# A change to a kernel

A Trainium2 kernel in raw Bass. Each change is traced through the code before it is run; then its result is given, and at the end why.

## The inputs

From the reference program:

~~~python
D_MODEL = 1024
BATCH = 1
SEQ = 256
DEPTH = 1
CTX_LEN = 256
GRID_W = 64
D_MIX = D_MODEL
RW_WIDTH = D_MIX // 2
RW_HEAD = 64
RW_HEADS = RW_WIDTH // RW_HEAD
DECAY_LORA = 64
AAA_LORA = 64
MLA_WIDTH = D_MIX - RW_WIDTH
MLA_HEADS = 8
QK_NOPE = 64
QK_ROPE = 32
QK_DIM = QK_NOPE + QK_ROPE
V_HEAD = MLA_WIDTH // MLA_HEADS
Q_LORA = 384
KV_LORA = 256
AXIS_DIM = QK_ROPE // 2
ROPE_THETA = 10000.0
Q_BLOCK = 128
NORM_EPS = 1e-6
LNX_EPS = 64e-5
ATTN_SCALE = QK_DIM ** -0.5
N_SHIFT = 3 * RW_WIDTH + 2 * DECAY_LORA + 2 * AAA_LORA
MLA_LAT = Q_LORA + KV_LORA + QK_ROPE
D_IN = N_SHIFT + RW_WIDTH + MLA_LAT + MLA_WIDTH
SPLITS = (N_SHIFT, N_SHIFT + RW_WIDTH, N_SHIFT + RW_WIDTH + MLA_LAT)
DEPTH_2 = 2
CHUNK = 64
SSM_WIDTH = D_MODEL // 4
SSM_GROUP = 16
SSM_GROUPS = SSM_WIDTH // SSM_GROUP
SSM_STATE = 64
GMLP_WIDTH = D_MODEL // 4
GMLP_HEADS = 4
GMLP_HEAD_DIM = GMLP_WIDTH // GMLP_HEADS
GMLP_WINDOW = 128
DIFF_WIDTH = D_MODEL // 2
DIFF_HEADS = 4
CONV_WIDTH = 3
def setup_inputs(seed=0):
    out = dict(first_inputs(seed))
    for name, value in second_inputs(seed + 1).items():
        if name != "x":
            out[name + "_2"] = value
    return out
def setup_inputs(seed=0):
    import zlib
    import numpy as np
    out = dict(_drawn_inputs(seed))
    spreads = {}
    factors = {'rw_w2': 8.0,
     'rw_a0': 7.277,
     'rw_kk': 5.737,
     'rw_ka': 6.059,
     'rw_lnx_g': 4.962,
     'rw_lnx_b': 8.0,
     'mla_q_norm_g': 8.0,
     'mla_kv_norm_g': 8.0,
     'mla_w_uq': 2.908,
     'ssm_a_re_2': 64.0,
     'ssm_a_im_2': 29.216,
     'ssm_log_dt_2': 29.504,
     'ssm_b_re_2': 40.856,
     'ssm_b_im_2': 43.128,
     'ssm_c_re_2': 40.608,
     'ssm_c_im_2': 41.2,
     'ssm_b_glu_2': 43.393,
     'gmlp_v_g_2': 5.746,
     'gmlp_b_s_2': 5.228,
     'q_norm_g_2': 4.509,
     'k_norm_g_2': 4.938,
     'subln_g_2': 4.937,
     'ffn_norm_g_2': 3.231,
     'conv_b_2': 3.173}
    for name, (base, spread) in spreads.items():
        noise = np.random.default_rng([zlib.crc32(name.encode()), seed]).standard_normal(out[name].shape)
        drawn = base * np.exp(spread * noise) if base else spread * noise
        out[name] = jnp.asarray(drawn.astype(out[name].dtype))
    for name, factor in factors.items():
        out[name] = (out[name] * factor).astype(out[name].dtype)
    return out
~~~

## The kernel

This version passes the check below. Parts that the changes do not touch are left out, as marked.

~~~python
from contextlib import ExitStack
from itertools import count as count_from
import math
import numpy as np
import concourse.bass as bass
from concourse import mybir
ALU = mybir.AluOpType
ACT = mybir.ActivationFunctionType
F32 = mybir.dt.float32
AX_X = mybir.AxisListType.X
MUL, ADD, SUB, MAX, POW = ALU.mult, ALU.add, ALU.subtract, ALU.max, ALU.pow
P = 128
D = 1024
SEQ = 256
KD = D // P
RW, HEAD, HEADS = 512, 64, 8
RB = RW // P
# ... lines 18 to 22 left out
EPS = 1e-6
DECAY = math.exp(-0.5)
DEPTH = 2
SSM, GROUPS, STATE = 256, 16, 64
ST = GROUPS * STATE // P
D_FF = 2816
FB = D_FF // P
PAIRS = 2
UP_TILES = FB // PAIRS
DOWN_K = 4
# ... lines 33 to 41 left out
COLS_1, COLS_2A, COLS_2B = {}, {}, {}
for table, rows in ((COLS_1, (("norm_g", 8), ("mu_prev", 14), ("mu_next", 14), ("w0", 8), ("a0", 8), ("kk", 4), ("ka", 4),
                              ("rk", 4), ("lnx_g", 4), ("lnx_b", 4), ("q_g", 3), ("kv_g", 2), ("ada_b", 24))),
                    (COLS_2A, (("conv01", 88), ("attn_g", 8), ("ffn_g", 8), ("ssm_d", 2), ("b_glu", 2), ("v_g", 2), ("sub_g", 1))),
                    (COLS_2B, (("conv2", 44), ("conv_b", 44), ("a_re", 8), ("a_im", 8)))):
    at = 0
    for name, n in rows:
        table[name] = at
        at += n
# ... lines 51 to 69 stand in the diff
    put("up_incl", (i[:, None] <= i[None, :]).astype(np.float32))
    put("lo_strict", (i[:, None] > i[None, :]).astype(np.float32))
    put("lo_incl", (i[:, None] >= i[None, :]).astype(np.float32))
    put("ident64", np.tile(np.eye(64), (2, 1)))
    put("quad_par", ((i[:, None] // 32) % 2 == np.arange(2)[None, :]).astype(np.float32))
    tok = np.arange(SEQ)
# ... lines 76 to 83 left out
    put("time", np.tile(np.arange(256, dtype=np.float32), (P, 1)))
# ... lines 85 to 95 left out
def weight_tiles(w):
    tiles = []
    def add(name, src, k, cols):
        s = src.rearrange("(k p) n -> p k n", p=P)
        half = (k + 1) // 2
# ... lines 101 to 115 left out
    for l in range(DEPTH):
# ... lines 117 to 120 left out
        for n in range(UP_TILES):
            parts = []
            for half in range(2):
                c0 = half * D_FF + n * PAIRS * P
# ... lines 125 to 131 left out
PROJ = [[("w", 0, 0, 128, 512), ("a", 0, 128, 128, 512), ("g", 0, 256, 128, 256), ("g", 1, 384, 128, 256)],
# ... lines 133 to 139 left out
SHIFTED = [(k, i) for tile in PROJ for k, i, *_ in tile if k in MU_BLOCK]
GATES = [(k, i) for tile in PROJ for k, i, *_ in tile if k in ("g", "gm")]
LATENTS = [(k, i) for tile in PROJ for k, i, *_ in tile if k in ("cq", "ckv", "kr")]
US = {key: n + 1 for n, key in enumerate(SHIFTED)}
# ... lines 144 to 150 stand in the diff
 sine ssq ssq_a ssq_f t64_diag t_inv tables u_theta us var_1 var_a var_f vec_step vg_n vg_rstd vg_var weights_used
 x1 x_again x_in xs xs_a y_cubic y_gelu y_half y_hat y_rstd y_tanh y_var z_f""".split()
def build(nc, w, consts, out):
    tiles = weight_tiles(w)
    index = {name: n for n, (name, _) in enumerate(tiles)}
# ... lines 156 to 164 left out
    with ExitStack() as ctx:
        def sb(name, shape, dt=F32):
            return ctx.enter_context(nc.sbuf_tensor(name, shape, dt))
        con = sb("con", [P, N_CONST])
        ring = sb("ring", [P, RING_1 * SLOT])
        xc = sb("xc", [P, 4, D])
        mixT = sb("mixT", [P, 8, SEQ])
        prm = sb("prm", [P, 104])
        prm2 = sb("prm2", [P, 432])
        small = sb("small", [P, 512])
        NW = 30600
        work = sb("work", [P, NW])
        def take_work(at, *shape):
            n = int(np.prod(shape))
            assert at + n <= NW, (at, n)
            v = work[:, at:at + n]
            if len(shape) > 1:
                names = "abcd"[:len(shape)]
                v = v.rearrange(f"p ({' '.join(names)}) -> p {' '.join(names)}", **{k: m for k, m in zip(names, shape)})
            return v
        def C(name, n=P, rows=P):
            return con[0:rows, CONST[name]:CONST[name] + n]
# ... lines 187 to 190 left out
        S = {n: ctx.enter_context(nc.semaphore(n)) for n in SEMAPHORES}
# ... lines 192 to 196 left out
        def turn(key, pool="short"):
            first, n = (0, 6) if pool == "short" else (6, 2)
            b, use = first + turns[pool] % n, turns[pool] // n
            turns[pool] += 1
            assert key not in place, key
            place[key] = (b, use + 1)
            return bank_free[b], use
        def bank_of(key):
            return bank[place[key][0]]
        def filling(key):
            return bank_full[place[key][0]], 1
        def when_full(key):
            return bank_full[place[key][0]], place[key][1]
        def emptying(key):
            return bank_free[place[key][0]], 1
        def when_empty(key):
            return bank_free[place[key][0]], place[key][1]
# ... lines 214 to 218 left out
        kk = take_work(1024, RB, 512)
# ... lines 220 to 231 left out
        mod_rows = take_work(A0, 2 * D)
        kT = take_work(A0, HEADS, 512)
        gm = take_work(A0 + 4096, RB, SEQ)
        B0 = A0 + 5120
        hT = take_work(B0, KD, 512)
        junk = take_work(B0, D)
        xs = take_work(B0 + 4096, 4, D)
        sqk = take_work(B0 + 4096, RB, 512)
        rn = take_work(28040, 512)
# ... lines 241 to 246 stand in the diff
        U0 = A0 + 11776
        vm = take_work(B0, 4, 512)
        qT = take_work(A0 + 7168, HEADS, SEQ)
# ... lines 250 to 255 left out
        gate_rows = take_work(28552, D)
# ... lines 257 to 326 left out
        def shift_dest(key):
            kind, i = key
# ... lines 329 to 341 left out
        def _(pe):
            mm, tr = nc.tensor.matmul, nc.tensor.transpose
            ident = C("ident")
            used, partly = [0], [0]
            def weights(name, *shape):
# ... lines 347 to 350 left out
                v = slot(n)[:, 0:int(np.prod(shape))]
                return v.rearrange("p (k n) -> p k n", k=shape[0])
            def weights_done(key=None, ins=None):
                if ins is not None:
# ... lines 355 to 401 stand in the diff
                b = bank_of(("hT", k))
# ... lines 403 to 410 stand in the diff
                for kind, i, off, rows, toks in blocks:
# ... lines 412 to 420 stand in the diff
            for c, (sq, blocks, t) in enumerate([(sq_q, 3, 0), (sq_q, 3, 1)] + [(sq_kv, 2, t) for t in range(4)]):
                for k in range(blocks):
                    ins = mm(b[:, c:c + 1], sq[:, k, P * t:P * t + P], C("ones", 1), start=(k == 0), stop=(k == blocks - 1))
# ... lines 424 to 436 left out
            modulation_rows(4)
            modulation_rows(5)
            pe.wait_ge(S["us"], US[("v", 3)])
            for t in range(4):
                pe.wait_ge(*turn(("vtok", t)))
                b = bank_of(("vtok", t))
# ... lines 443 to 449 stand in the diff
                    pe.wait_ge(*turn(("q", t, j)))
                    b = bank_of(("q", t, j))
                    for k in range(3):
                        ins = mm(b[:, 0:e - a], lat_q[:, k, P * t:P * t + P], wt[:, k, a:e], start=(k == 0), stop=(k == 2))
                    ins.then_inc(*filling(("q", t, j)))
            weights_done(("q", 1, 1))
            wt = weights("ukv", 2, 1024)
# ... lines 457 to 471 left out
            for k in range(RB):
                pe.wait_ge(*turn(("kk_x", k)))
                b = bank_of(("kk_x", k))
                mm(b[:, :], C("expand", 512, 8)[:, P * k:P * k + P], rn[0:8, :], start=True, stop=True).then_inc(*filling(("kk_x", k)))
# ... lines 476 to 787 left out
            def project_out(l, name, tag):
                for j in range(2):
                    wt = weights((name, j) if l is None else (name, l, j), KD, 512)
# ... lines 791 to 803 left out
            for l in range(DEPTH):
# ... lines 805 to 816 left out
                wt = weights(("in2", l, 0), KD, 512)
# ... lines 818 to 969 left out
                for n in range(UP_TILES):
                    wt = weights(("up", l, n), 2 * KD, 256)
# ... lines 972 to 986 left out
                for n in range(DOWN_TILES):
                    rows = min(DOWN_K, FB - n * DOWN_K)
                    wt = weights(("down", l, n), rows, 1024)
                    for q in range(rows):
                        k = DOWN_K * n + q
                        pe.wait_ge(S["act_T"], FB * l + k + 1)
# ... lines 993 to 1002 left out
        @block.scalar
        def _(act):
            A = nc.scalar
# ... lines 1006 to 1048 stand in the diff
            sq_done = 0
            for blocks in PROJ:
                for kind, i, off, rows_, toks in blocks:
                    key = (kind, i)
                    act.wait_ge(*when_full(key))
                    b = bank_of(key)
                    if kind in MU_BLOCK:
# ... lines 1056 to 1059 left out
                        src = b[:, 0:toks].rearrange("p (s n) -> p s n", s=segs)
                        A.activation(ubuf[:, shifted % 2, 0:segs, 1:SEQ + 1], src, ACT.Copy)
                        A.activation(shift_dest(key), b[:, 0:toks], ACT.Identity, scale=small[:, 72 + m:73 + m]).then_inc(*emptying(key))
# ... lines 1063 to 1066 left out
                    elif kind in ("g", "gm"):
                        if gated >= 2:
                            act.wait_ge(*when_empty(GATES[gated - 2]))
                        A.activation(gtmp[:, gated % 2, :], b[:, 0:SEQ], ACT.Tanh, scale=0.5).then_inc(S["g_tanh"], 1)
                        gated += 1
                    elif kind == "kr":
                        A.activation(krT[0:32, :], b[0:32, :], ACT.Copy).then_inc(*emptying(key))
# ... lines 1074 to 1077 left out
                    if kind == "v":
                        act.wait_ge(S["kkf"], i + 1)
                        A.activation(sqk[:, i, :], kk[:, i, :], ACT.Square).then_inc(S["kk_sq"], 1)
            for t in range(4):
                act.wait_ge(*when_full(("vtok", t)))
                b = bank_of(("vtok", t))
                A.activation(vtok[:, t, :], b[:, :], ACT.Copy).then_inc(*emptying(("vtok", t)))
            act.wait_ge(S["rstd_lat"], 1)
            for t in range(2):
                for j, (a, e) in enumerate(((0, 480), (480, 768))):
                    act.wait_ge(*when_full(("q", t, j)))
                    b = bank_of(("q", t, j))
                    A.activation(qtok[:, t, a:e], b[:, 0:e - a], ACT.Copy, scale=small[:, 126 + t:127 + t]).then_inc(*emptying(("q", t, j)))
            for t in range(4):
                for j in range(2):
                    act.wait_ge(*when_full(("kv", t, j)))
                    b = bank_of(("kv", t, j))
                    src = b[:, :].rearrange("p (h n) -> p h n", h=4)
                    r = small[:, 128 + t:129 + t]
                    A.activation(vm[:, t, SEQ * j:SEQ * j + SEQ].rearrange("p (h n) -> p h n", h=4), src[:, :, 64:128], ACT.Copy, scale=r)
                    A.activation(ktok[:, t, :].rearrange("p (h n) -> p h n", h=8)[:, 4 * j:4 * j + 4, 0:64], src[:, :, 0:64], ACT.Copy, scale=r).then_inc(*emptying(("kv", t, j)))
# ... lines 1099 to 1103 left out
            for i in range(N + 1):
                if i < N:
# ... lines 1106 to 1109 left out
                    A.activation(prob[:, q, :], b[:, :], ACT.Exp, bias=small[:, 167 + q:168 + q], scale=ATTN_SCALE,
                                       accum_out=small[:, 170 + q:171 + q]).then_inc(*emptying(("s", i)))
# ... lines 1112 to 1246 left out
            for l in range(DEPTH):
# ... lines 1248 to 1319 left out
                def score_weights(n):
# ... lines 1321 to 1325 left out
                    for a, h in enumerate(heads):
                        q = 8 * t + 4 * c + h
                        ins = A.activation(probs[t][:, h, c, :], b[:, keys * a:keys * a + keys], ACT.Exp,
                                           bias=small[:, 16 + q:17 + q], scale=0.125, accum_out=small[:, 32 + q:33 + q])
                    ins.then_inc(*emptying(("ds", l, n)))
                def take_weights(n):
# ... lines 1332 to 1334 left out
                    A.activation(wT2[:, n, :], b[:, :], ACT.Copy).then_inc(*emptying(key))
# ... lines 1336 to 1341 left out
                for j in range(2):
                    act.wait_ge(*when_full(("doT", l, j)))
                    b = bank_of(("doT", l, j))
                    A.activation(mixT[:, 4 + 2 * j:6 + 2 * j, :].rearrange("p a b -> p (a b)"), b[:, :], ACT.Copy, scale=small[:, 366:367]).then_inc(*emptying(("doT", l, j)))
# ... lines 1346 to 1350 left out
                def gelu_part(m):
                    act.wait_ge(S["gelu_in"], FB * l + m + 1)
                    A.activation(ge[:, m % 2, 1, :], ge[:, m % 2, 0, :], ACT.Tanh, scale=GELU_C).then_inc(S["gelu_tanh"], 1)
                for m in range(FB):
                    act.wait_ge(*when_full(("up", l, m)))
                    b = bank_of(("up", l, m))
                    if m >= 2:
                        act.wait_ge(S["act_T"], FB * l + m - 1)
                    A.activation(hp[:, m % 2, :, 2:SEQ + 2], b[:, :].rearrange("p (a n) -> p a n", a=2), ACT.Copy)
                    for half in range(2):
                        ins = A.activation(cv[:, m % 2, half, :], b[:, SEQ * half:SEQ * half + SEQ], ACT.Identity, scale=k2(l, "conv2", 1, FB * half + m),
                                           bias=k2(l, "conv_b", 1, FB * half + m))
# ... lines 1363 to 1367 left out
        def _(vec):
            V = nc.vector
            TS, TT, STT, TC = V.tensor_scalar, V.tensor_tensor, V.scalar_tensor_tensor, V.tensor_copy
            def per(v, n, count):
                return v.rearrange("p (c o) -> p c o", o=1).to_broadcast([P, count, n])
            def rep(v, count):
                return v.rearrange("p (o n) -> p o n", o=1).to_broadcast([P, count, v.shape[1]])
            vec.wait_ge(S["c_tanh"], 1)
# ... lines 1376 to 1397 stand in the diff
            vec.wait_ge(S["vec_step"], next(vec_steps))
            TS(small[:, 88:104], col("w0", 16), 0.5, None, MUL).then_inc(S["vec_step"], 1)
            vec.wait_ge(S["vec_step"], next(vec_steps))
# ... lines 1401 to 1411 stand in the diff
                TT(small[:, 32 + 8 * j:40 + 8 * j], b[:, j, 0:8], col("ada_b", 8), ADD).then_inc(S["vec_step"], 1)
                vec.wait_ge(S["vec_step"], next(vec_steps))
                ins = TT(small[:, 16 + 8 * j:24 + 8 * j], b[:, j, 8:16], col("ada_b", 8, 8), ADD)
            ins.then_inc(*emptying("mod"))
            vec.wait_ge(*when_empty("mod"))
            STT(out=small[:, 16:24], in0=small[:, 16:24], scalar=1.0, in1=col("norm_g", 8), op0=ADD, op1=MUL).then_inc(S["vec_step"], 1)
            vec.wait_ge(S["vec_step"], next(vec_steps))
            ins = STT(out=small[:, 24:32], in0=small[:, 24:32], scalar=1.0, in1=col("norm_g", 8), op0=ADD, op1=MUL)
# ... lines 1420 to 1431 stand in the diff
                    key = (kind, i)
                    if kind in MU_BLOCK:
                        m, segs = MU_BLOCK[kind] + i, toks // SEQ
                        vec.wait_ge(*when_empty(key))
                        dst = shift_dest(key)[:, 0:toks].rearrange("p (s n) -> p s n", s=segs)
                        u = ubuf[:, shifted % 2, 0:segs, :]
                        STT(out=dst, in0=u[:, :, 0:SEQ], scalar=col("mu_prev", 1, m), in1=dst, op0=MUL, op1=ADD).then_inc(S["vec_step"], 1)
                        vec.wait_ge(S["vec_step"], next(vec_steps))
                        STT(out=dst, in0=u[:, :, 2:SEQ + 2], scalar=col("mu_next", 1, m), in1=dst, op0=MUL, op1=ADD).then_inc(S["us"], 1)
                        shifted += 1
                        if kind == "k":
                            vec.wait_ge(S["us"], US[key])
                            TS(kk[:, i, :], kb[:, i, :], col("kk", 1, i), None, MUL).then_inc(S["kkf"], 1)
                    elif kind in ("g", "gm"):
                        vec.wait_ge(*when_full(key))
                        b = bank_of(key)
# ... lines 1448 to 1453 stand in the diff
            vec.wait_ge(S["vec_step"], next(vec_steps))
            TS(small[:, 122:126], b[:, 2:6], 1.0 / KV_LORA, EPS, MUL, ADD).then_inc(*emptying("lat_ssq"))
            def rotate(v, t):
                n = v.shape[1]
                v = v.rearrange("p h (a f n) -> p h a f n", a=2, f=2)
                cs, sn = (C(name, 32)[:, 16 * t:16 * t + 16].rearrange("p (o a n) -> p o a n", o=1, a=2).to_broadcast([P, n, 2, 8]) for name in ("cos_ax", "sin_ax"))
# ... lines 1460 to 1473 left out
            TC(krt, b[:, 0:128].rearrange("p (t n) -> p t n", t=4)).then_inc(*emptying("krt"))
            vec.wait_ge(*when_empty("krt"))
            for t in range(2):
                rotate(krt[:, t:t + 1, :], t).then_inc(S["vec_step"], 1)
                vec.wait_ge(S["vec_step"], next(vec_steps))
# ... lines 1479 to 1486 stand in the diff
            for t in range(4):
                TC(ktok[:, t, :].rearrange("p (h n) -> p h n", h=8)[:, :, 64:96], krt[:, t:t + 1, :].to_broadcast([P, 8, 32])).then_inc(S["k_tok"], 1)
            for t in range(2):
# ... lines 1490 to 1494 left out
            TC(rn[0:8, :], b[0:8, :]).then_inc(*emptying("rn_T"))
            for k in range(RB):
                vec.wait_ge(*when_full(("kk_x", k)))
                b = bank_of(("kk_x", k))
                TT(kk[:, k, :], kk[:, k, :], b[:, :], MUL).then_inc(*emptying(("kk_x", k)))
            for j in range(4):
                vec.wait_ge(*when_full(("qT", j)))
                b = bank_of(("qT", j))
                TC(qT[0:QK, 2 * j:2 * j + 2, :].rearrange("p a b -> p (a b)"), b[0:QK, :]).then_inc(*emptying(("qT", j)))
            for h in range(1, HEADS, 2):
                vec.wait_ge(*when_full(("kT", h)))
                b = bank_of(("kT", h))
                TC(kT[0:QK, h, :], b[0:QK, :]).then_inc(*emptying(("kT", h)))
            N = 2 * HEADS
            def take_o(k):
                vec.wait_ge(*when_full(("o", k)))
                b = bank_of(("o", k))
                STT(out=mixT[:, 4 + k, :], in0=b[:, 0:SEQ], scalar=0.5, in1=gm[:, k, :], op0=MUL, op1=MUL).then_inc(*emptying(("o", k)))
# ... lines 1513 to 1529 left out
            def masked(dst, key, mask):
                vec.wait_ge(*when_full(key))
                b = bank_of(key)
                TT(dst, b[:, :].rearrange("p (a b) -> p a b", a=4), rep(C(mask), 4), MUL).then_inc(*emptying(key))
# ... lines 1534 to 1538 left out
                    ins = V.tensor_tensor_scan(LL[:, k, :], C("ones"), thw[:, k, :], 0.0, MUL, ADD)
# ... lines 1540 to 1600 left out
            def turn_blocks(n):
                if n % 2:
# ... lines 1603 to 1606 left out
                    for q in range(4):
                        rows = slice(32 * q, 32 * q + 32)
                        ins = V.transpose(sq_c[rows, :].rearrange("p (t n) -> p n t", t=32)[:, first_instance(n):first_instance(n) + 8, :], nt_sb[rows, :, rows])
                    ins.then_inc(S["block_T"], 1)
            def invert(p):
# ... lines 1612 to 1624 left out
                for b in (2, 4, 8, 16):
# ... lines 1626 to 1628 left out
                    rows = b if b < 16 else 4
# ... lines 1630 to 1916 left out
            for l in range(DEPTH):
# ... lines 1918 to 2112 left out
                def gate_part(m):
                    vec.wait_ge(S["gelu_tanh"], FB * l + m + 1)
                    p = m % 2
                    STT(out=ge[:, p, 1, :], in0=ge[:, p, 1, :], scalar=1.0, in1=cv[:, p, 0, :], op0=ADD, op1=MUL).then_inc(S["vec_step"], 1)
                    vec.wait_ge(S["vec_step"], next(vec_steps))
                    STT(out=actT[:, m, :], in0=ge[:, p, 1, :], scalar=0.5, in1=cv[:, p, 1, :], op0=MUL, op1=MUL).then_inc(S["act_T"], 1)
# ... lines 2119 to 2143 left out
                    vec.wait_ge(*when_empty(("down", l, q)))
        @block.gpsimd
        def _(pool):
            G = nc.gpsimd
# ... lines 2148 to 2156 stand in the diff
            rsqrt(small[:, 126:132], small[:, 120:126]).then_inc(S["rstd_lat"], 1)
            pool.wait_ge(*when_empty("kk_len"))
            rsqrt(small[:, 256:288], small[:, 256:288]).then_inc(S["kk_rn"], 1)
            off_steps = count_from(1)
            for n in range(8):
# ... lines 2162 to 2164 left out
                if d == 0:
                    if n == 4:
                        pool.wait_ge(*when_empty(("corner", 0)))
                    for q in range(4):
                        rows = slice(32 * q, 32 * q + 32)
                        G.tensor_copy(sq_c[rows, :].rearrange("p (t n) -> p n t", t=32)[:, first_instance(n):first_instance(n) + 8, :], nt_sb[rows, :, rows]).then_inc(S["off_step"], 1)
                        pool.wait_ge(S["off_step"], next(off_steps))
                for half in range(2):
                    lo, hi = 64 * half + 32 * d, 64 * half + 32 * (1 - d)
                    G.tensor_copy(offs[p][lo:lo + 32, il, :, 0:32], nt_sb[lo:lo + 32, :, hi:hi + 32]).then_inc(S["off_step"], 1)
                    pool.wait_ge(S["off_step"], next(off_steps))
                lo, hi = 64 * d, 64 * (1 - d)
                G.tensor_copy(offs[p][lo:lo + 64, il, :, 32:96], nt_sb[lo:lo + 64, :, hi:hi + 64]).then_inc(S["off_made"], 1)
# ... lines 2178 to 2181 left out
            G.memset(small[:, 383:384], 0.0).then_inc(S["y_rstd"], 1)
            def raw_angles(l):
                pool.wait_ge(S["u_theta"], l + 1)
                G.tensor_tensor(ang, small[:, 448:456].rearrange("p (c o) -> p c o", o=1).to_broadcast([P, ST, SEQ]),
                                     C("time", SEQ).rearrange("p (o n) -> p o n", o=1).to_broadcast([P, ST, SEQ]), MUL).then_inc(S["angle_raw"], 1)
# ... lines 2187 to 2189 left out
            for l in range(DEPTH):
# ... lines 2191 to 2194 left out
                for s in range(ST):
# ... lines 2196 to 2199 left out
                    G.tensor_tensor(pr1[:, s % 2, :], g, csc[:, s, 0:2, :].rearrange("p a b -> p (a b)"), MUL).then_inc(S["rotated"], 1)
                    G.tensor_tensor(pr2[:, s % 2, :], g, csc[:, s, 1:3, :].rearrange("p a b -> p (a b)"), MUL).then_inc(S["rotated"], 1)
# ... lines 2202 to 2207 left out
                    rsqrt(small[:, 352 + 4 * t:356 + 4 * t], small[:, 344 + 4 * t:348 + 4 * t]).then_inc(S["d_rstd"], 1)
                pool.wait_ge(*when_empty(("out2", l, 1, 1)))
                pool.wait_ge(S["var_a"], 2 * l + 1)
                rsqrt(small[:, 258:260], small[:, 256:258]).then_inc(S["rstd_a"], 1)
# ... lines 2212 to 2217 stand in the diff
                    count[0] += 1
                def spread(src, rows, n):
                    return src.rearrange("(o n) -> o n", o=1).to_broadcast([rows, n])
                count = [0]
                for c, part in enumerate(("re", "im")):
# ... lines 2223 to 2233 left out
                for q, name in enumerate(("lambda_q1_2", "lambda_q2_2", "lambda_k1_2", "lambda_k2_2")):
                    go(lam_b[:, q, :], spread(w[name][l], P, 64))
                go(ldt_b, spread(w["ssm_log_dt_2"][l], P, 16))
# ... lines 2237 to 2242 stand in the diff
                    sp.wait_ge(*when_empty(("st", 4)))
                    sp.wait_ge(*when_empty(("st", 5)))
                    sp.dma_start(xc[:, 0:2, :], w["x"].rearrange("a (t p) d -> p (a t) d", p=P)).then_inc(S["x_again"], 16)
                if name in ("final_g", ("out", 0)):
                    sp.wait_ge(*when_empty(("st", 2)))
                    sp.wait_ge(*when_empty(("st", 3)))
                if name == ("out", 1):
                    sp.wait_ge(*when_empty(("corner", 1)))
                if replaces[n] is not None:
                    sem, value = released[replaces[n]]
                    sp.wait_ge(sem, value)
                elif slot_of[n] >= RING_1:
                    sp.wait_ge(*when_full(("y", 0)))
                if name[0] == "up" and name[2] == 3 and name[1] + 1 < DEPTH:
                    sp.wait_ge(S["rstd_a"], 2 * name[1] + 1)
                    load_params(name[1] + 1)
                for (a, e), shape, src in parts:
                    dst = slot(n)[:, a:e]
                    if shape:
                        dst = dst.rearrange("p (k n) -> p k n", k=shape[0])
                    sp.dma_start(dst, src).then_inc(slot_full[slot_of[n]], 16)
            for q in range(4):
                sp.wait_ge(*when_empty(("down", DEPTH - 1, q)))
            sp.dma_start(out.rearrange("a (t p) d -> p (a t) d", p=P), xc[:, 0:2, :]).then_inc(S["out_done"], 16)
            sp.wait_ge(S["out_done"], 16)
# ... lines 2268 to 2282 left out
~~~

## The check

Each version is built for the chip and then run in the instruction-level simulator with its race detector on. The run must end, and the outputs must be finite and agree with the reference within bounds. A version can fail by a data race, a semaphore race, a deadlock, NaN or inf, wrong values, a read of memory that it has not written, or a refusal by the build. The simulator fills memory that was never written with NaN and refuses most reads of bytes that still belong to an earlier tile.

## Change 1, to the kernel above

~~~diff
--- before.py
+++ after.py
@@ -51,19 +51,20 @@
     table["all"] = at
 CONST = {}
 at = 0
-for name, n in (("ident", 128), ("half_ones", 128), ("ones", 128), ("up_strict", 128), ("up_incl", 128), ("lo_strict", 128),
+for name, n in (("ident", 128), ("row_sel", 2), ("negpow", 1), ("half_ones", 128), ("ones", 128), ("up_strict", 128), ("up_incl", 128), ("lo_strict", 128),
                 ("lo_incl", 128), ("ident64", 64), ("quad_par", 2), ("cos_ax", 32), ("sin_ax", 32), ("cos_d", 64), ("sin_d", 64),
-                ("time", 256), ("group_par", 128), ("state_par", 2), ("head_sel", 32), ("expand", 512), ("window", 128),
-                ("negpow", 1)):
+                ("time", 256), ("group_par", 128), ("state_par", 2), ("head_sel", 32), ("expand", 512), ("window", 128)):
     CONST[name] = at
     at += n
 N_CONST = at
+N_FIRST = CONST["half_ones"]
 def shape_constants():
     c = np.zeros((P, N_CONST), np.float32)
     i = np.arange(P)
     def put(name, a):
         c[:a.shape[0], CONST[name]:CONST[name] + a.shape[1]] = a
     put("ident", np.eye(P))
+    put("row_sel", (i[:, None] % 32 == np.arange(2)[None, :]).astype(np.float32))
     put("half_ones", (i[:, None] // 64 == i[None, :] // 64).astype(np.float32))
     put("ones", np.ones((P, P)))
     put("up_strict", (i[:, None] < i[None, :]).astype(np.float32))
@@ -144,7 +145,7 @@
 ORDER = ((2, 3, 0, 1), (3, 2, 1, 0))
 SCORES = [(0, (0, 1, 2, 3))] * 2 + [(1, (0, 1))] * 2 + [(1, (2, 3))] * 2
 BLOCK = 32
-SEMAPHORES = """a_bar_sc act_T angle angle_raw b_spread bk_ch block_T bonus_in c0 c_masked c_silu c_tanh consts crow d_bias d_hat
+SEMAPHORES = """a_bar_sc act_T cc_zero first_consts hT_even hT_odd ssq_ctx angle angle_raw b_spread bk_ch block_T bonus_in c0 c_masked c_silu c_tanh consts crow d_bias d_hat
  d_rstd d_var d_w decays derived dt_exp e_made ends g_tanh gelu_in gelu_tanh h0 hp_pads k_tok kk_rn kk_sq kkf
  lam_exp lam_sum lora lw_in m_bias m_prob mix_gmlp mix_rw mix_ssm mod_cols off_made off_step out_done p2_load pads
  params_1 params_2 q_tok qk_rot qk_rstd qk_var rk_used rotated rotated_used rstd_1 rstd_a rstd_f rstd_lat scanned
@@ -241,6 +242,7 @@
         ubuf = take_work(B0 + 8192, 2, 2, 258)
         gtmp = take_work(B0 + 9224, 2, SEQ)
         crow, cth = take_work(B0 + 9736, P), take_work(B0 + 9864, P)
+        cc = take_work(B0 + 10632, KD, 32)
         prow = take_work(B0 + 9992, P)
         prow2 = take_work(B0 + 10120, 4, P)
         lora = take_work(29576, 2, 512)
@@ -355,47 +357,40 @@
                     ins.then_inc(S["weights_used"], 1)
                     partly[0] += 1
                 released.append((bank_full[place[key][0]], place[key][1]) if ins is None else (S["weights_used"], partly[0]))
-            pe.wait_ge(S["consts"], 16)
+            pe.wait_ge(S["first_consts"], 16)
             pe.wait_ge(S["c_silu"], 1)
             pe.wait_ge(*turn("ccol"))
             b = bank_of("ccol")
             tr(b[:, 0:16], crow[0:16, :], ident[0:16, 0:16]).then_inc(*filling("ccol"))
             pe.wait_ge(*when_empty("ccol"))
-            cc = small[:, 0:16].rearrange("p (j k) -> p k j", j=2)
             def modulation_rows(n):
                 wt = weights(("ada", n), KD, 512)
                 pe.wait_ge(*turn(("mod_row", n)))
                 b = bank_of(("mod_row", n))
-                for k in range(KD):
-                    ins = mm(b[0:2, :], cc[:, k, :], wt[:, k, :], start=(k == 0), stop=(k == KD - 1))
+                for half in range(2):
+                    for q in range(4):
+                        k = 2 * q + half
+                        ins = mm(b[32 * q:32 * q + 32, :], cc[:, k, :], wt[:, k, :], start=(half == 0), stop=(half == 1))
                 ins.then_inc(*filling(("mod_row", n)))
                 weights_done(("mod_row", n))
-            def modulation_columns(key, rows, ns):
-                for n in ns:
-                    pe.wait_ge(*when_empty(("mod_row", n)))
-                pe.wait_ge(*turn(key))
+            def modulation_columns(key, rows, n, ns):
+                pe.wait_ge(*when_empty(("mod_row", n)))
+                if n == ns[0]:
+                    pe.wait_ge(*turn(key))
                 b = bank_of(key)
-                for m in range(4 * len(ns)):
-                    ins = tr(b[:, 2 * m:2 * m + 2], rows[0:2, P * m:P * m + P], ident[0:2, 0:2])
-                ins.then_inc(*filling(key))
+                for m in range(4 * (n - ns[0]), 4 * (n - ns[0]) + 4):
+                    ins = mm(b[:, 2 * m:2 * m + 2], rows[:, P * m:P * m + P], C("row_sel", 2), start=True, stop=True)
+                if n == ns[-1]:
+                    ins.then_inc(*filling(key))
             modulation_rows(0)
             modulation_rows(1)
+            modulation_columns("mod", mod_rows, 0, range(4))
             pe.wait_ge(S["params_1"], 16 * 13)
             pe.wait_ge(*turn("prm"))
             b = bank_of("prm")
             tr(b[:, 0:COLS_1["all"]], prow[0:COLS_1["all"], :], ident[0:COLS_1["all"], 0:COLS_1["all"]]).then_inc(*filling("prm"))
-            pe.wait_ge(S["params_2"], 16 * 24)
-            pe.wait_ge(*turn("prm2"))
-            b = bank_of("prm2")
-            at = 0
-            for l in range(DEPTH):
-                for n, rows in enumerate((COLS_2A["all"], COLS_2B["all"])):
-                    ins = tr(b[:, at:at + rows], prow2[0:rows, 2 * l + n, :], ident[0:rows, 0:rows])
-                    at += rows
-            ins.then_inc(*filling("prm2"))
             modulation_rows(2)
-            modulation_rows(3)
-            modulation_columns("mod", mod_rows, range(4))
+            modulation_columns("mod", mod_rows, 1, range(4))
             pe.wait_ge(S["xs"], 4)
             for k in range(KD):
                 pe.wait_ge(*turn(("hT", k)))
@@ -403,8 +398,9 @@
                 for t in range(4):
                     ins = tr(b[:, P * t:P * t + P], xs[:, t, P * k:P * k + P], ident)
                 ins.then_inc(*filling(("hT", k)))
-            for k in range(KD):
-                pe.wait_ge(*when_empty(("hT", k)))
+            modulation_columns("mod", mod_rows, 2, range(4))
+            modulation_rows(3)
+            modulation_columns("mod", mod_rows, 3, range(4))
             for n, blocks in enumerate(PROJ):
                 width = blocks[-1][2] + blocks[-1][3]
                 wt = weights(("in", n), KD, width)
@@ -412,9 +408,22 @@
                     pe.wait_ge(*turn((kind, i)))
                     b = bank_of((kind, i))
                     for k in range(KD):
+                        if kind == "w":
+                            pe.wait_ge(S[("hT_even", "hT_odd")[k % 2]], k // 2 + 1)
                         ins = mm(b[0:rows, 0:toks], wt[:, k, off:off + rows], hT[:, k, 0:toks], start=(k == 0), stop=(k == KD - 1))
                     ins.then_inc(*filling((kind, i)))
                 weights_done((kind, i))
+                if n == 0:
+                    pe.wait_ge(S["params_2"], 16 * 24)
+                    pe.wait_ge(*turn("prm2"))
+                    b = bank_of("prm2")
+                    at = 0
+                    for l in range(DEPTH):
+                        for j, rows in enumerate((COLS_2A["all"], COLS_2B["all"])):
+                            ins = tr(b[:, at:at + rows], prow2[0:rows, 2 * l + j, :], ident[0:rows, 0:rows])
+                            at += rows
+                    ins.then_inc(*filling("prm2"))
+            pe.wait_ge(S["consts"], 16)
             pe.wait_ge(*when_empty(("kr", 0)))
             pe.wait_ge(*turn("lat_ssq"))
             b = bank_of("lat_ssq")
@@ -443,7 +452,8 @@
                 for k in range(RB):
                     ins = tr(b[:, P * k:P * k + P], vb[:, k, P * t:P * t + P], ident)
                 ins.then_inc(*filling(("vtok", t)))
-            modulation_columns("mod_gate", gate_rows, range(4, 6))
+            for n in range(4, 6):
+                modulation_columns("mod_gate", gate_rows, n, range(4, 6))
             wt = weights("uq", 3, 768)
             for t in range(2):
                 for j, (a, e) in enumerate(((0, 480), (480, 768))):
@@ -1006,43 +1016,33 @@
             for j, name in enumerate(("c", "c_ctx")):
                 src = w[name].rearrange("a (k p) -> (a k) p", p=P) if name == "c" else w[name].rearrange("(k p) -> k p", p=P)
                 act.dma_start(crow[8 * j:8 * j + 8, :], src).then_inc(S["crow"], 16)
-            act.dma_start(con[:, :], consts).then_inc(S["consts"], 16)
+            act.dma_start(con[:, 0:N_FIRST], consts[:, 0:N_FIRST]).then_inc(S["first_consts"], 16)
             for j, name in enumerate(("x", "ctx")):
                 act.dma_start(xc[:, 2 * j:2 * j + 2, :], w[name].rearrange("a (t p) d -> p (a t) d", p=P)).then_inc(S["x_in"], 16)
-            rows = {"norm_g": w["norm_g"][0], "mu_prev": w["shift_mu"][0, 0], "mu_next": w["shift_mu"][0, 1], "w0": w["rw_w0"][0].rearrange("d n -> (d n)"),
-                    "a0": w["rw_a0"][0].rearrange("d n -> (d n)"), "kk": w["rw_kk"][0], "ka": w["rw_ka"][0], "rk": w["rw_rk"][0].rearrange("h n -> (h n)"),
-                    "lnx_g": w["rw_lnx_g"][0], "lnx_b": w["rw_lnx_b"][0], "q_g": w["mla_q_norm_g"][0], "kv_g": w["mla_kv_norm_g"][0],
-                    "ada_b": w["ada_b"][0]}
-            for name, src in rows.items():
-                n = src.shape[0] // P
-                act.dma_start(prow[COLS_1[name]:COLS_1[name] + n, :], src.rearrange("(k p) -> k p", p=P)).then_inc(S["params_1"], 16)
-            for j, name in enumerate(("rw_w2", "rw_a2")):
-                act.dma_start(lora[:, j, :], w[name][0].rearrange("d e n -> (d e) n")).then_inc(S["lora"], 16)
-            for l in range(DEPTH):
-                a, b = prow2[:, 2 * l, :], prow2[:, 2 * l + 1, :]
-                flat = {"attn_g": "attn_norm_g_2", "ffn_g": "ffn_norm_g_2", "ssm_d": "ssm_d_2", "b_glu": "ssm_b_glu_2", "v_g": "gmlp_v_g_2", "sub_g": "subln_g_2"}
-                loads = [(a, COLS_2A["conv01"] + 44 * q, w["conv_w_2"][l, q].rearrange("(k p) -> k p", p=P)) for q in range(2)]
-                loads += [(a, COLS_2A[n], w[full_name][l].rearrange("(k p) -> k p", p=P)) for n, full_name in flat.items()]
-                loads += [(b, COLS_2B["conv2"], w["conv_w_2"][l, 2].rearrange("(k p) -> k p", p=P)),
-                          (b, COLS_2B["conv_b"], w["conv_b_2"][l].rearrange("(k p) -> k p", p=P)),
-                          (b, COLS_2B["a_re"], w["ssm_a_re_2"][l].rearrange("(t g) p -> t (g p)", g=2)),
-                          (b, COLS_2B["a_im"], w["ssm_a_im_2"][l].rearrange("(t g) p -> t (g p)", g=2))]
-                for tile, r, src in loads:
-                    act.dma_start(tile[r:r + src.shape[0], :], src).then_inc(S["params_2"], 16)
             act.wait_ge(S["crow"], 32)
             A.activation(cth[0:16, :], crow[0:16, :], ACT.Tanh, scale=0.5).then_inc(S["c_tanh"], 1)
             act.wait_ge(S["x_in"], 32)
-            for t in range(4):
+            for t in range(2):
                 A.activation(junk, xc[:, t, :], ACT.Square, accum_out=small[:, 112 + t:113 + t]).then_inc(S["ssq"], 1)
                 act.wait_ge(S["ssq"], t + 1)
-            act.wait_ge(S["mod_cols"], 1)
+            def take_row(n):
+                act.wait_ge(*when_full(("mod_row", n)))
+                b = bank_of(("mod_row", n))
+                A.activation(mod_rows[:, 512 * n:512 * n + 512], b[:, :], ACT.Copy).then_inc(*emptying(("mod_row", n)))
+            for n in range(3):
+                take_row(n)
             for k in range(0, KD, 2):
                 act.wait_ge(*when_full(("hT", k)))
                 b = bank_of(("hT", k))
+                A.activation(hT[:, k, :], b[:, :], ACT.Copy).then_inc(*emptying(("hT", k)))
+            take_row(3)
+            act.wait_ge(S["mod_cols"], 1)
+            for k in range(0, KD, 2):
+                act.wait_ge(*when_empty(("hT", k)))
                 for j in range(2):
-                    ins = A.activation(hT[:, k, SEQ * j:SEQ * j + SEQ], b[:, SEQ * j:SEQ * j + SEQ], ACT.Identity,
-                                       bias=small[:, 32 + 8 * j + k:33 + 8 * j + k], scale=small[:, 16 + 8 * j + k:17 + 8 * j + k])
-                ins.then_inc(*emptying(("hT", k)))
+                    h = hT[:, k, SEQ * j:SEQ * j + SEQ]
+                    ins = A.activation(h, h, ACT.Identity, bias=small[:, 32 + 8 * j + k:33 + 8 * j + k], scale=small[:, 16 + 8 * j + k:17 + 8 * j + k])
+                ins.then_inc(S["hT_even"], 1)
             act.wait_ge(S["pads"], 1)
             act.wait_ge(S["c0"], 1)
             shifted = gated = 0
@@ -1376,22 +1376,25 @@
             STT(out=crow[0:16, :], in0=cth[0:16, :], scalar=1.0, in1=crow[0:16, :], op0=ADD, op1=MUL).then_inc(S["c_silu"], 1)
             vec.wait_ge(*when_full("ccol"))
             b = bank_of("ccol")
-            TS(small[:, 0:16], b[:, 0:16], 0.5, None, MUL).then_inc(*emptying("ccol"))
+            vec.wait_ge(S["cc_zero"], 1)
+            TS(cc[:, :, 0:2], b[:, 0:16].rearrange("p (j k) -> p k j", j=2), 0.5, None, MUL).then_inc(*emptying("ccol"))
+            vec.wait_ge(S["x_in"], 32)
+            for t in range(2, 4):
+                STT(out=xs[:, t, :], in0=xc[:, t, :], scalar=1.0, in1=xc[:, t, :], op0=MUL, op1=MUL, accum_out=small[:, 112 + t:113 + t]).then_inc(S["ssq_ctx"], 1)
+            vec.wait_ge(S["ssq_ctx"], 2)
+            vec.wait_ge(S["ssq"], 2)
+            TS(small[:, 116:120], small[:, 112:116], 1.0 / D, EPS, MUL, ADD).then_inc(S["var_1"], 1)
             def take_row(n, dst):
                 vec.wait_ge(*when_full(("mod_row", n)))
                 b = bank_of(("mod_row", n))
-                TC(dst, b[0:2, :]).then_inc(*emptying(("mod_row", n)))
-            take_row(0, mod_rows[0:2, 0:512])
-            take_row(1, mod_rows[0:2, 512:1024])
+                TC(dst, b[:, :]).then_inc(*emptying(("mod_row", n)))
+            vec.wait_ge(S["rstd_1"], 1)
+            for t in range(4):
+                TS(xs[:, t, :], xc[:, t, :], small[:, 116 + t:117 + t], None, MUL).then_inc(S["xs"], 1)
             vec.wait_ge(*when_full("prm"))
             b = bank_of("prm")
             TC(prm[:, 0:COLS_1["all"]], b[:, 0:COLS_1["all"]]).then_inc(*emptying("prm"))
             vec.wait_ge(*when_empty("prm"))
-            vec.wait_ge(*when_full("prm2"))
-            b = bank_of("prm2")
-            TC(prm2[:, 0:430], b[:, 0:430]).then_inc(*emptying("prm2"))
-            vec.wait_ge(S["ssq"], 4)
-            TS(small[:, 116:120], small[:, 112:116], 1.0 / D, EPS, MUL, ADD).then_inc(S["var_1"], 1)
             TT(small[:, 72:86], col("mu_prev", 14), col("mu_next", 14), ADD).then_inc(S["vec_step"], 1)
             vec.wait_ge(S["vec_step"], next(vec_steps))
             TS(small[:, 72:86], small[:, 72:86], -1.0, 1.0, MUL, ADD).then_inc(S["vec_step"], 1)
@@ -1401,11 +1404,10 @@
             TS(small[:, 104:108], col("ka", 4), 0.5, None, MUL).then_inc(S["vec_step"], 1)
             vec.wait_ge(S["vec_step"], next(vec_steps))
             TS(small[:, 108:112], col("ka", 4), -0.5, 1.0, MUL, ADD).then_inc(S["c0"], 1)
-            vec.wait_ge(S["rstd_1"], 1)
-            for t in range(4):
-                TS(xs[:, t, :], xc[:, t, :], small[:, 116 + t:117 + t], None, MUL).then_inc(S["xs"], 1)
-            take_row(2, mod_rows[0:2, 1024:1536])
-            take_row(3, mod_rows[0:2, 1536:2048])
+            for k in range(1, KD, 2):
+                vec.wait_ge(*when_full(("hT", k)))
+                b = bank_of(("hT", k))
+                TC(hT[:, k, :], b[:, :]).then_inc(*emptying(("hT", k)))
             vec.wait_ge(*when_full("mod"))
             b = bank_of("mod")[:, 0:32].rearrange("p (m j) -> p j m", j=2)
             for j in range(2):
@@ -1420,12 +1422,11 @@
             ins.then_inc(S["mod_cols"], 1)
             vec.wait_ge(S["mod_cols"], 1)
             for k in range(1, KD, 2):
-                vec.wait_ge(*when_full(("hT", k)))
-                b = bank_of(("hT", k))
+                vec.wait_ge(*when_empty(("hT", k)))
                 for j in range(2):
-                    ins = TS(hT[:, k, SEQ * j:SEQ * j + SEQ], b[:, SEQ * j:SEQ * j + SEQ], small[:, 16 + 8 * j + k:17 + 8 * j + k],
-                             small[:, 32 + 8 * j + k:33 + 8 * j + k], MUL, ADD)
-                ins.then_inc(*emptying(("hT", k)))
+                    h = hT[:, k, SEQ * j:SEQ * j + SEQ]
+                    ins = TS(h, h, small[:, 16 + 8 * j + k:17 + 8 * j + k], small[:, 32 + 8 * j + k:33 + 8 * j + k], MUL, ADD)
+                ins.then_inc(S["hT_odd"], 1)
             shifted = gated = 0
             for blocks in PROJ:
                 for kind, i, off, rows_, toks in blocks:
@@ -1448,6 +1449,10 @@
                         gated += 1
                         vec.wait_ge(S["g_tanh"], gated)
                         STT(out=(grw if kind == "g" else gm)[:, i, :], in0=gtmp[:, (gated - 1) % 2, :], scalar=1.0, in1=b[:, 0:SEQ], op0=ADD, op1=MUL).then_inc(*emptying(key))
+                if blocks is PROJ[0]:
+                    vec.wait_ge(*when_full("prm2"))
+                    b = bank_of("prm2")
+                    TC(prm2[:, 0:430], b[:, 0:430]).then_inc(*emptying("prm2"))
             vec.wait_ge(*when_full("lat_ssq"))
             b = bank_of("lat_ssq")
             TS(small[:, 120:122], b[:, 0:2], 1.0 / Q_LORA, EPS, MUL, ADD).then_inc(S["vec_step"], 1)
@@ -1479,8 +1484,8 @@
             vec.wait_ge(*when_full("kk_len"))
             b = bank_of("kk_len")
             TS(small[:, 256:288], b[:, 0:32], 1e-24, None, MAX).then_inc(*emptying("kk_len"))
-            take_row(4, gate_rows[0:2, 0:512])
-            take_row(5, gate_rows[0:2, 512:1024])
+            take_row(4, gate_rows[:, 0:512])
+            take_row(5, gate_rows[:, 512:1024])
             vec.wait_ge(*when_full("mod_gate"))
             b = bank_of("mod_gate")[:, 0:16].rearrange("p (m j) -> p j m", j=2)
             TT(small[:, 64:72], b[:, 0, :], col("ada_b", 8, 16), ADD).then_inc(*emptying("mod_gate"))
@@ -2148,9 +2153,10 @@
             def rsqrt(out_, in_):
                 rows, n = in_.shape
                 return G.tensor_tensor(out_, in_, C("negpow", 1, rows).to_broadcast([rows, n]), POW)
+            G.memset(cc, 0.0).then_inc(S["cc_zero"], 1)
             G.memset(ubuf[:, :, :, 0], 0.0)
             G.memset(ubuf[:, :, :, SEQ + 1], 0.0).then_inc(S["pads"], 1)
-            pool.wait_ge(S["consts"], 16)
+            pool.wait_ge(S["first_consts"], 16)
             pool.wait_ge(S["var_1"], 1)
             rsqrt(small[:, 116:120], small[:, 116:120]).then_inc(S["rstd_1"], 1)
             pool.wait_ge(*when_empty("lat_ssq"))
@@ -2212,6 +2218,29 @@
                 G.memset(hp[:, :, :, 0:2], 0.0).then_inc(S["hp_pads"], 1)
         @block.sync
         def _(sp):
+            def load_first_vectors():
+                rows = {"norm_g": w["norm_g"][0], "mu_prev": w["shift_mu"][0, 0], "mu_next": w["shift_mu"][0, 1], "w0": w["rw_w0"][0].rearrange("d n -> (d n)"),
+                        "a0": w["rw_a0"][0].rearrange("d n -> (d n)"), "kk": w["rw_kk"][0], "ka": w["rw_ka"][0], "rk": w["rw_rk"][0].rearrange("h n -> (h n)"),
+                        "lnx_g": w["rw_lnx_g"][0], "lnx_b": w["rw_lnx_b"][0], "q_g": w["mla_q_norm_g"][0], "kv_g": w["mla_kv_norm_g"][0],
+                        "ada_b": w["ada_b"][0]}
+                for name, src in rows.items():
+                    n = src.shape[0] // P
+                    sp.dma_start(prow[COLS_1[name]:COLS_1[name] + n, :], src.rearrange("(k p) -> k p", p=P)).then_inc(S["params_1"], 16)
+            def load_later_vectors():
+                sp.dma_start(con[:, N_FIRST:N_CONST], consts[:, N_FIRST:N_CONST]).then_inc(S["consts"], 16)
+                for j, name in enumerate(("rw_w2", "rw_a2")):
+                    sp.dma_start(lora[:, j, :], w[name][0].rearrange("d e n -> (d e) n")).then_inc(S["lora"], 16)
+                for l in range(DEPTH):
+                    a, b = prow2[:, 2 * l, :], prow2[:, 2 * l + 1, :]
+                    flat = {"attn_g": "attn_norm_g_2", "ffn_g": "ffn_norm_g_2", "ssm_d": "ssm_d_2", "b_glu": "ssm_b_glu_2", "v_g": "gmlp_v_g_2", "sub_g": "subln_g_2"}
+                    loads = [(a, COLS_2A["conv01"] + 44 * q, w["conv_w_2"][l, q].rearrange("(k p) -> k p", p=P)) for q in range(2)]
+                    loads += [(a, COLS_2A[n], w[full_name][l].rearrange("(k p) -> k p", p=P)) for n, full_name in flat.items()]
+                    loads += [(b, COLS_2B["conv2"], w["conv_w_2"][l, 2].rearrange("(k p) -> k p", p=P)),
+                              (b, COLS_2B["conv_b"], w["conv_b_2"][l].rearrange("(k p) -> k p", p=P)),
+                              (b, COLS_2B["a_re"], w["ssm_a_re_2"][l].rearrange("(t g) p -> t (g p)", g=2)),
+                              (b, COLS_2B["a_im"], w["ssm_a_im_2"][l].rearrange("(t g) p -> t (g p)", g=2))]
+                    for tile, r, src in loads:
+                        sp.dma_start(tile[r:r + src.shape[0], :], src).then_inc(S["params_2"], 16)
             def load_params(l):
                 def go(dst, src):
                     sp.dma_start(dst, src).then_inc(S["p2_load"], 16)
@@ -2237,6 +2266,10 @@
                 go(wglu, w["ssm_w_glu_2"][l].rearrange("(k p) n -> p k n", p=P))
                 assert count[0] == P2_DMAS, count
             for n, (name, parts) in enumerate(tiles):
+                if name == ("ada", 3):
+                    load_first_vectors()
+                if name == ("in", 1):
+                    load_later_vectors()
                 if n == first_2:
                     sp.wait_ge(S["bk_ch"], 8)
                     load_params(0)
~~~

### Trace

1. The hunks in order.
   - Constants: `row_sel` (2) and `negpow` (1) move behind `ident`; `N_FIRST = CONST["half_ones"]` = 128 + 2 + 1 = 131.
   - Semaphores added: `cc_zero first_consts hT_even hT_odd ssq_ctx`.
   - New buffer `cc` at B0+10632, shape [128, 8, 32].
   - PE: `modulation_rows` writes four 32-partition quadrants. `modulation_columns` becomes per-row-tile matmuls, taking its bank at the first tile. `prm2` moves behind the first projection, and `hT` transposes move between column pieces 1 and 2.
   - PE gate columns: the same function, called for n = 4 and 5.
   - Scalar: loads only the first constants, squares 2 tiles, copies mod rows 0–3, copies even `hT` raw, then modulates in SBUF.
   - Vector: `cc`, squares of tiles 2 and 3, odd `hT` copies and modulation, `prm2` copy moved.
   - Pool: memset of `cc`, wait on `first_consts`.
   - Sync: vector loads before `("ada", 3)` and `("in", 1)`.

2. Constants. Is anything read before its DMA? `con[:, 0:N_FIRST]` carries `ident`, `row_sel` and `negpow`. PE waits `S["first_consts"], 16` before `ident` is used, and Pool waits the same before `negpow`. The first printed PE use of a later constant, `C("ones", 1)`, comes behind `pe.wait_ge(S["consts"], 16)`. The `put("negpow")` line is among those left out; the name still exists in `CONST`. This closes for the printed reads.

3. `cc`. It runs from B0+10632 to B0+10888, and `prow2` ends at B0+10120+512 = B0+10632, so the two abut without overlap. Pool zeroes all 256 columns and increments `cc_zero`; Vector waits for it and writes `cc[:, :, 0:2]`; PE waits for `ccol` to be emptied, which that write signals. Whether a buffer in an unprinted line covers these bytes before `modulation_rows(5)` cannot be told from the printed lines.

4. Row matmuls. For `half` = 0 the k values are 0, 2, 4, 6, going to partitions 0, 32, 64, 96 with start set; for `half` = 1 they are 1, 3, 5, 7 with start clear. Does one start erase another quadrant's partial sum? The Trainium skill's PSUM page says a first matmul clears bits over the bank times the quadrants it writes, and that groups in different quadrants of one bank are independent. Each quadrant has exactly one start. The output is 32 partitions of zero-padded rows, of which rows 32q and 32q+1 matter, and `row_sel` (i % 32 == j) adds the four. The arithmetic holds. All 128 partitions of `rows` are written by `TC(dst, b[:, :])` or the Scalar copy, so nothing unwritten is multiplied.

5. The bank held open by the columns. `turn` uses `first, n = (0, 6)` for the default pool and returns `bank_free[b], use` with `use = turns // 6`. PE program order now calls it as follows, numbering `ccol` as 0:
   - 0 `ccol`, bank 0
   - 1 `mod_row 0`, bank 1
   - 2 `mod_row 1`, bank 2
   - 3 `mod`, bank 3 (taken in `modulation_columns("mod", mod_rows, 0, range(4))`, since `n == ns[0]`)
   - 4 `prm`, bank 4
   - 5 `mod_row 2`, bank 5
   - `modulation_columns(..., 1, ...)` takes no turn
   - 6 `hT 0`, bank 0, waits for free ≥ 1
   - 7 `hT 1`, bank 1, free ≥ 1
   - 8 `hT 2`, bank 2, free ≥ 1
   - 9 `hT 3`, bank 3, free ≥ 1.

   Is bank 3 released by then? Its only first use is `mod`. Were the left-out initial value of `turns` not zero, `hT 3` would still be the sixth turn after `mod`, and so the same bank.

6. Who frees `mod`. The increment is Vector's `ins.then_inc(*emptying("mod"))`, behind `vec.wait_ge(*when_full("mod"))`. The fill increment is issued only under `if n == ns[-1]: ins.then_inc(*filling(key))`, that is n = 3. In PE order the n = 3 call stands after the whole `for k in range(KD)` loop of `hT`, and after `modulation_rows(3)`. So PE at `hT 3` waits for Vector; Vector, even if it reaches the `mod` wait, waits for PE's column piece 3, which stands behind `hT 3` on the same queue. Before that, Vector itself stops at `when_full(("hT", 3))` in its odd loop, which PE has not filled. Either way the cycle is closed.

7. Could any other increment satisfy `bank_free[3] >= 1`? `emptying(key)` names the bank through `place[key][0]`, and no key with bank 3 precedes `hT 3` except `mod`. Could `mod` lie in the other pool? The call is `turn(key)` with the default `pool="short"`, and `hT` is `turn(("hT", k))`, the same pool. No escape is visible.

8. Does PE get as far as `hT 3`? `ccol`, `mod_row 0` and `mod_row 1` are emptied by Vector and by Scalar's `take_row`. `xs` reaches 4 after `rstd_1`, which needs `var_1`, which needs `ssq` 2 and `ssq_ctx` 2; all precede any wait on `hT` or `mod`. `params_1` needs `load_first_vectors` on Sync before `("ada", 3)`; the transfers are waited on only by PE. Banks 0–2 for `hT` 0–2 are free once those rows are copied. PE therefore arrives at the turn for `hT 3` and stops there.

9. Other places, briefly. Vector's square into `xs[:, 2:4]` is fenced by `ssq_ctx` ≥ 2 before the later `xs` write. The in-place `hT` modulation waits for its copy through `when_empty(("hT", k))` and for `mod_cols`. PE's projection waits for `hT_even` / `hT_odd` at k // 2 + 1: 1 for k = 0 and 4 for k = 7, with one increment per block on each engine. Each closes.

10. Weighing. The wait on bank 3 is met on every schedule, before any projection result, and depends on no unseen value. Overlap of `cc` or the widened `gate_rows` with unprinted buffers is only possible and comes later. The forecast is a deadlock, with PE waiting at `hT 3` for `mod` to be emptied while the last piece of `mod` stands behind that wait.

Verdict before the run: it deadlocks (chance of passing: 3 in 100).

### Result

The version deadlocked.

~~~text
DeadlockException: Deadlock detected!
simulate(): machine quiescent with 54 timeline(s) still parked — deadlock:
  core 0 I-118: parked on SemWait { wait: SyncWait { sync_type: semaphore, id: 208, ant_name: Some("bank_free3"), wait_mode: sem_ge_imm, wait_value: Some(1), wait_reg: None }, receive_overhead_ns: 29 }
~~~

## Trying a fix

Steps 5 and 6 found it: `bank_free3` with `wait_value: Some(1)` is the turn of `hT 3` on bank 3, held by `mod`. A repair that keeps `mod` in the short pool must leave fewer than six short-pool turns from opening `mod` to its last piece. Opening it after the `hT` loop leaves one.

~~~diff
--- before.py
+++ after.py
@@ -385,5 +385,4 @@
             modulation_rows(0)
             modulation_rows(1)
-            modulation_columns("mod", mod_rows, 0, range(4))
             pe.wait_ge(S["params_1"], 16 * 13)
             pe.wait_ge(*turn("prm"))
@@ -391,5 +390,4 @@
             tr(b[:, 0:COLS_1["all"]], prow[0:COLS_1["all"], :], ident[0:COLS_1["all"], 0:COLS_1["all"]]).then_inc(*filling("prm"))
             modulation_rows(2)
-            modulation_columns("mod", mod_rows, 1, range(4))
             pe.wait_ge(S["xs"], 4)
             for k in range(KD):
@@ -399,5 +397,6 @@
                     ins = tr(b[:, P * t:P * t + P], xs[:, t, P * k:P * k + P], ident)
                 ins.then_inc(*filling(("hT", k)))
-            modulation_columns("mod", mod_rows, 2, range(4))
+            for n in range(3):
+                modulation_columns("mod", mod_rows, n, range(4))
             modulation_rows(3)
             modulation_columns("mod", mod_rows, 3, range(4))
~~~

With `ccol` as turn 0, `hT` takes turns 5 to 12, `mod` 13 and `mod_row 3` 14. Their banks' previous users are all emptied before Scalar or Vector needs `mod`, so the cycle is gone. Turn numbers from the projection on stay the same. The risk left is a hidden fault: `cc` or the widened `gate_rows` may overlap an unprinted buffer, or a moved load may race. Chance of passing: 77 in 100.

The patched version passed the check.

The run confirms that the cycle on `mod` is gone and that no other fault that the check can find stood behind it; the patched version was not run on a chip. The patch cures the fault. It gives up a part of the change: column pieces 0 and 1 no longer stand before the `hT` transposes. The `mod_gate` calls take no turn between their two pieces and need no mending.

## Why change 1 failed

The rule comes from the kernel's own code: `turn` hands out the six short banks in rotation and makes PE wait until the previous tenant is emptied, so a tenant must be filled before its bank comes round again. Before the change, `modulation_columns` took and filled the bank in one call, with no other turn between. A chip runs the same waits and would hang; the Trainium skill's hang page lists an unsatisfiable set of semaphore waits as a cause.

The trace in hindsight. Steps 5 and 6 decided it, and both hold.

One detail of step 1 is false: it says that `row_sel` moves behind `ident`, but `row_sel` is a new constant and only `negpow` moves. The value of `N_FIRST` and the later steps do not depend on that.

Step 5 allowed for an unprinted start of `turns`; the message settles that bank 3 is the one. Step 3 left open whether `cc` overlaps an unprinted buffer, and step 10 the same for the widened `gate_rows`. The patched version keeps both as they were, so the checker finds no fault there. The deadlocked run stopped before the widened `gate_rows` was written and before the last reads of `cc`. Step 2's `put("negpow")` line is left out too, and the pass covers it for the checker.

To carry over. When a bank is taken at the first of several pieces and filled only at the last, count the turns of its rotating pool in between: if they come back to that bank before the last piece on the same queue, PE waits on itself.
